# A change to a kernel

A Trainium2 kernel in raw Bass. Each change is traced through the code before it is run; then its result is given, and at the end why.

## The inputs

From the reference program:

~~~python
D_MODEL = 2048
BATCH = 1
SEQ = 256
DEPTH = 1
N_HEADS = 8
N_KV_HEADS = 2
HEAD_DIM = 128
ATTN_WIDTH = N_HEADS * HEAD_DIM
KV_WIDTH = N_KV_HEADS * HEAD_DIM
ROPE_THETA = 500000.0
ROPE_FRACTION = 4
IDX_HEADS = 16
IDX_DIM = 64
TOPK_MAX = 256
Q_BLOCK = 128
POOL_GROUPS = 4
POOL_WINDOWS = (2, 4, 8, 16)
POOL_WIDTH = D_MODEL - ATTN_WIDTH
POOL_GROUP_DIM = POOL_WIDTH // POOL_GROUPS
MIX_WIDTH = ATTN_WIDTH + POOL_WIDTH
N_EXPERT_GROUPS = 4
EXPERTS_PER_GROUP = 8
N_EXPERTS = N_EXPERT_GROUPS * EXPERTS_PER_GROUP
EXPERT_TOPK = 2
D_EXPERT = 512
NORM_EPS = 1e-6
PROJ_SPLITS = (ATTN_WIDTH, KV_WIDTH, KV_WIDTH, IDX_HEADS * IDX_DIM, IDX_DIM, IDX_HEADS, POOL_WIDTH)
PROJ_WIDTH = sum(PROJ_SPLITS)
DEPTH_2 = 2
BLOCK = 128
LRU_WIDTH = 1024
LRU_BLOCKS = 8
LRU_BLOCK_DIM = LRU_WIDTH // LRU_BLOCKS
CONV_WIDTH = 4
LRU_C = 8.0
SWA_Q_HEADS = 16
SWA_KV_HEADS = 2
SWA_HEAD_DIM = 64
SWA_GROUP = SWA_Q_HEADS // SWA_KV_HEADS
SWA_WIDTH = SWA_Q_HEADS * SWA_HEAD_DIM
WINDOW = 128
def setup_inputs(seed=0):
    out = dict(first_inputs(seed))
    for name, value in second_inputs(seed + 1).items():
        if name != "x":
            out[name + "_2"] = value
    return out
def setup_inputs(seed=0):
    import zlib
    import numpy as np
    out = dict(_drawn_inputs(seed))
    spreads = {}
    factors = {'norm1_g': 5.511,
     'q_norm_g': 8.0,
     'k_norm_g': 8.0,
     'pool_scale': 5.719,
     'norm2_g': 3.677,
     'l0_gate_x_b_2': 64.0,
     'l0_gate_a_b_2': 64.0,
     'l0_sinks_2': 7.796,
     'l1_q_norm_2': 8.0,
     'l1_kv_norm_2': 8.0,
     'l1_lambda_q1_2': 21.667,
     'l1_lambda_q2_2': 17.362,
     'l1_subln_2': 36.375,
     'l0_conv_b_2': 3.555}
    for name, (base, spread) in spreads.items():
        noise = np.random.default_rng([zlib.crc32(name.encode()), seed]).standard_normal(out[name].shape)
        drawn = base * np.exp(spread * noise) if base else spread * noise
        out[name] = __import__('jax').numpy.asarray(drawn.astype(out[name].dtype))
    for name, factor in factors.items():
        out[name] = (out[name] * factor).astype(out[name].dtype)
    return out
~~~

## The kernel

This version passes the check below. Parts that the changes do not touch are left out, as marked.

~~~python
from contextlib import ExitStack
import numpy as np
import concourse.bass as bass
from concourse import mybir
ALU = mybir.AluOpType
ACT = mybir.ActivationFunctionType
AX = mybir.AxisListType
F32 = mybir.dt.float32
F32R = mybir.dt.float32r
I32 = mybir.dt.int32
P = 128
D = 2048
S = 256
NT = S // P
KD = D // P
EPS = 1e-6
UNIT = 2048
HALF = UNIT // 2
LAND = (9, 7)
PARTS = 4
SLOTS = 12
NEG = -1.0e38
TAKEN = -3.0e38
N_EXPERTS, N_GROUPS, PER_GROUP, DE = 32, 4, 8, 512
CAP = 32
MAX_TILES = 2 * S // CAP + N_EXPERTS - 1
LAMBDA_INIT = 0.8 - 0.6 * float(np.exp(-0.3))
LRU_C = 8.0
POOL_WINDOWS = (2, 4, 8, 16)
COLS = {}
def _cols():
    at = 0
    for name, n in (("c", 16), ("b_ada", 96), ("norm1_g", 16), ("q_norm_g", 1), ("k_norm_g", 1),
                    ("pool_scale", 8), ("norm2_g", 16), ("gain0", 16), ("gain1", 16), ("gain_f", 16),
                    ("conv_w", 32), ("conv_b", 8), ("gx_b", 8), ("ga_b", 8), ("lam", 8),
                    ("q_norm", 6), ("kv_norm", 4), ("subln", 1), ("sinks", 16), ("dl", 256)):
        COLS[name] = (at, n)
        at += n
    return at
NCOLS = _cols()
CONST = {}
def _const_cols():
    at = 0
    for name, n in (("ident", 128), ("tri", 128), ("rot1", 128), ("rot2", 128), ("rot3", 128),
                    ("cos1", 256), ("sin1", 256), ("cos2", 256), ("sin2", 256), ("cos3", 256),
                    ("sin3", 256), ("causal", 512), ("band", 256), ("icount", 64), ("slot", 128),
                    ("group", 4), ("rev", 8), ("tile", 48), ("cap", 8)):
        CONST[name] = (at, n)
        at += n
    return at
NCONST = _const_cols()
def constants():
    t = np.zeros((P, NCONST), np.float32)
    def put(name, a):
        lo, n = CONST[name]
        t[:, lo:lo + n] = np.asarray(a, np.float32).reshape(P, n)
# ... lines 57 to 62 left out
        rot = np.zeros((P, P))
# ... lines 64 to 85 left out
    put("slot", np.broadcast_to(np.tile(np.arange(CAP), P // CAP)[None], (P, P)))
# ... lines 87 to 91 left out
class Order:
# ... lines 93 to 105 left out
        self.lagged = []
        self.ahead = []
    def add(self, engine, *step):
        assert step not in self.at[engine], step
        self.steps[engine].append(step)
        self.at[engine][step] = len(self.steps[engine])
    def piece(self, key, h, floats, engine, *step):
        if h == 0:
            self.units.append(key)
        self.pieces_of.setdefault(key, []).append(len(self.pieces))
        self.pieces.append((self.units.index(key), h * floats, floats))
        self.freed_by.append((engine, step))
    def will_split_mix(self, name):
        self.ahead += [((name, n), h) for h in range(2) for n in range(2)]
        self.will_split([(name, n) for n in range(2, KD)])
    def will_split(self, keys):
        self.ahead += [(key, h) for key in keys for h in range(2)]
    def load(self, n=1):
        for key, h in self.ahead[:n]:
            q = len(self.halves)
            self.halves.append(len(self.pieces))
            self.halves_of.setdefault(key, []).append(q)
            self.piece(key, h, 6 * P if key[0] == "uq" else HALF, "dve", "lo", q)
            self.add("act", "hi", q)
            self.add("dve", "lo", q)
        del self.ahead[:n]
    def tick(self):
        now, self.lagged = self.lagged, []
        for n, what, x in now:
            if n > 1:
                self.lagged.append((n - 1, what, x))
            else:
                what(x)
    def drain(self):
        while self.lagged:
            self.tick()
    def mix_head(self, name, *groups):
        for n in range(2):
            self.add("pe", "part", (name, n), 0)
            self.last_use[self.halves_of[name, n][0]] = ("part", (name, n), 0)
            self.load()
            self.tick()
        self.drain()
        self.split_mix(name, *groups)
        self.misc.append(("ssum", name))
    def proj(self, x, halves=None, post=None, loads=1, between=None, first=0):
        if halves is None:
            keys = [(*x, 0), (*x, 1)] if x[0] in PAIRS else [x]
            halves = [q for key in keys for q in self.halves_of[key]]
        for i, q in enumerate(halves):
            if i < first:
                continue
            step = ("proj", x) if i == len(halves) - 1 else ("part", x, i)
            self.add("pe", *step)
            self.last_use[q] = step
            if i < len(halves) - 1:
                self.load()
                if between:
                    between()
        self.acc.append(("proj", x))
        self.add("act", "evac", x)
        if x[0] == "wi":
            self.add("pe", "wiT")
            self.misc.append(("wiT",))
            self.add("dve", "wi")
        if post == "res":
            self.add("dve", "res", x)
            self.add("act", "sq", x)
        self.load(loads)
        if between:
            between()
        self.tick()
        if post == "nr":
            self.lagged.append((1, self.norm_head, x))
            self.lagged.append((2, self.norm_tail, x))
            self.lagged.append((3, self.rotate, x))
        if post == "r":
            self.lagged.append((1, self.rotate, x))
        if post == "res":
            self.lagged.append((2, self.sum_squares, x))
    def sum_squares(self, x):
        self.add("pe", "ss", x)
    def norm_input(self, name):
        self.add("dve", "ssum", name)
        self.add("act", "sqrtn", name)
        self.add("dve", "rstd", name)
        self.add("dve", "scaled", name, 0)
        for g in range(4):
            if g < 3:
                self.add("dve", "scaled", name, g + 1)
            for c in range(4 * g, 4 * g + 4):
                self.add("act", "hh", name, c)
                self.add("dve", "hl", name, c)
    def split_mix(self, name, *groups):
        for c in groups:
            self.add("act", "mh", name, c)
            self.add("dve", "ml", name, c)
    def norm_head(self, x):
        self.add("pe", "nrm", x)
        self.misc.append(("nrm", x))
        self.add("dve", "nrm", x)
    def norm_tail(self, x):
        self.add("act", "sqrt", x)
        self.add("dve", "qn", x)
    def rotate(self, x):
        self.add("pe", "rot", x)
        (self.early if x[0] in ("k", "ki", "qi", "q") else self.misc).append(("rot", x))
        self.add("dve", "rot", x)
    def job(self, j):
        self.add("pe", "S", j)
        self.add("dve", "soft", j)
        self.lagged.append((1, self.exponents, j))
        self.lagged.append((2, self.scale, j))
        self.lagged.append((3, self.turn, j))
        self.lagged.append((4, self.values, j))
    def exponents(self, j):
        self.add("act", "exp", j)
    def scale(self, j):
        self.add("dve", "scale", j)
    def turn(self, j):
        self.add("pe", "T", j)
        self.add("act", "pt", j)
    def values(self, j):
        self.add("pe", "O", j)
        self.add("dve", "out", j)
ADA_RATE = 0.85
PAIRS = ("v", "bv", "dv")
def order_a():
# ... lines 234 to 237 left out
    def ada_t(b):
        o.add("pe", "adaT", b)
        o.add("dve", "adaT", b)
    def ada(b, q):
        if q == 1 and ("adaT", b - 1) not in o.at["pe"] and b:
            ada_t(b - 1)
        for h in range(2):
            o.piece(("ada", b, q), h, HALF, "pe", "ada", b, q)
        o.add("pe", "ada", b, q)
        if q == 3:
            o.add("act", "evac", ("ada", b))
# ... lines 249 to 272 left out
    for c in range(KD + 1):
# ... lines 274 to 276 left out
        if c:
            o.add("dve", "hl", "x", c - 1)
    o.load(2)
    left = [(b, q) for b in range(8, 24) for q in range(4)]
    owed = [0.0]
    def between():
        owed[0] += ADA_RATE
        while owed[0] >= 1 and left:
            owed[0] -= 1
            b, q = left.pop(0)
            ada(b, q)
    idx = [(qt, c) for qt in range(2) for c in range(8)]
    for x, post in rest:
        o.proj(x, post=post, between=between)
        if x[0] == "q":
            for _ in range(2):
                i = idx.pop(0)
                o.add("pe", "idx", i)
                o.acc.append(("idx", i))
                o.add("act", "evac", ("idx", i))
                o.add("dve", "idx", i)
    while len(left) % 4:
        ada(*left.pop(0))
    done = 24 - len(left) // 4
    ada_t(done - 1)
    o.add("dve", "topk", 0)
    o.proj(("p", 0))
    o.proj(("p", 1))
    o.tick()
    o.job(0)
    o.proj(("p", 2))
    o.add("dve", "pool", 0)
    o.add("dve", "topk", 1)
    o.proj(("p", 3))
    o.job(1)
    o.add("dve", "pool", 1)
    o.proj(("p", 4))
    o.proj(("p", 5))
    o.job(2)
    o.proj(("p", 6))
    o.add("dve", "pool", 2)
    o.tick()
    o.proj(("p", 7))
    o.job(3)
    o.add("dve", "pool", 3)
    o.tick()
    o.tick()
    for g in range(4):
        for dc in range(2):
            o.add("pe", "pmm", (g, dc))
            o.acc.append(("pmm", (g, dc)))
            o.add("act", "evac", ("pmm", (g, dc)))
    o.split_mix("wo", 2, 3, 0)
    o.mix_head("wo", 1)
    for n in range(KD):
        o.proj(("wo", n), post="res", between=between, first=int(n < 2))
    while left:
        ada(*left.pop(0))
    ada_t(23)
    o.add("dve", "cols")
    o.drain()
    o.add("dve", "ssum", "wo")
    o.add("act", "sqrtn", "wo")
    o.add("dve", "rstd", "wo")
    o.acc.append(("router",))
    for c in range(KD):
# ... lines 343 to 348 left out
    for tt in range(NT):
        for q in range(4):
            o.add("pe", "h2t", (tt, q))
            o.acc.append(("h2t", (tt, q)))
            o.add("act", "evac", ("h2t", (tt, q)))
    o.add("dve", "top1")
    o.add("act", "pexp")
# ... lines 356 to 360 left out
def order_bc():
# ... lines 362 to 365 left out
    o.will_split(ahead)
    o.will_split_mix("wb")
    ahead = [("cq", n) for n in range(6)] + [("ckv", n) for n in range(4)] + [("kr", 0)]
    ahead += [(name, n) for name in ("dk", "dq") for n in range(8)]
    ahead += [("dv", n, h) for n in range(4) for h in range(2)]
    ahead += [(name, n) for name in ("dg", "mg") for n in range(8)]
    ahead += [("uq", 4), ("uq", 5), ("uq", 0), ("uq", 1), ("ukv", 0), ("ukv", 1)]
    ahead += [("uq", 2), ("uq", 3)]
    o.will_split(ahead)
    o.ahead += [(("ukv", n), h) for h in range(2) for n in (2, 3)]
    o.will_split_mix("wc")
    o.misc.append(("ssum", "moe"))
    for n in range(KD):
        o.add("dve", "res", ("moe", n))
        o.add("act", "sq", ("moe", n))
        o.add("pe", "ss", ("moe", n))
    o.load(PARTS)
    o.norm_input("moe")
    for n in range(2):
        o.proj(("bk", n))
    o.proj(("bv", 0))
    for n in range(8):
        o.proj(("bq", n))
    jobs = [("b", g, hh, qt) for g in range(2) for hh in range(2) for qt in range(2)]
    def lru_gates(p):
        for n in (2 * p, 2 * p + 1):
            o.add("pe", "lgate", n)
            if n % 2:
                o.acc.append(("lgate", n))
            o.add("act", "evac", ("lgate", n))
            o.add("dve", "lruA", n)
    def lru_decay(p):
        o.add("act", "lruB", p)
        o.add("dve", "lruC", p)
    def lru_scan(p):
        o.add("act", "lruD", p)
        for n in (2 * p, 2 * p + 1):
            o.add("dve", "lruE", n)
# ... lines 404 to 452 left out
    def dkz(p):
        o.add("dve", "dkz", p)
    def dnorm_squares(p):
        o.add("act", "dsq", p)
    def dnorm_sums(p):
        o.add("pe", "dn", p)
        o.misc.append(("dn", p))
        o.add("dve", "dn", p)
    def dnorm_apply(p):
        o.add("act", "dsqrt", p)
        o.add("dve", "dfin", p)
# ... lines 464 to 478 left out
    def q_up(u):
        for h, c in enumerate((2 * u, 2 * u + 1)):
            o.proj(("qn", c) if c < 8 else ("qr", c - 8), halves=[o.halves_of["uq", u][h]],
                   post=None if c < 8 else "r")
    def kv_up(u):
        for c in (2 * u, 2 * u + 1):
            o.proj(("kn", c), halves=[o.halves_of["ukv", u][0]], loads=c % 2)
        o.proj(("vm", u), halves=[o.halves_of["ukv", u][1]])
# ... lines 487 to 517 left out
A = order_a()
BC = order_bc()
def program(nc, t):
    with ExitStack() as ctx:
        def sb(name, shape, dt=F32):
            return ctx.enter_context(nc.sbuf_tensor(name, shape, dt))
        def sem(name):
            return ctx.enter_context(nc.semaphore(name))
        X = sb("X", [P, KD, S])
        low = sb("low", [P, 48, S])
        cst = sb("cst", [P, NCONST])
        col = sb("col", [P, NCOLS])
        SB = sb("SB", [P, 2, 4, S])
        PTS = sb("PTS", [P, NT, 4, P])
        ones = sb("ones", [P, P])
# ... lines 533 to 540 left out
        def inside(name, shape, dt, kib):
            return nc.alloc_sbuf_tensor_at(name, shape, dt, offset=arena_at + 1024 * kib)
        WH = inside("WH", [P, PARTS, HALF], F32R, 0)
        WL = inside("WL", [P, PARTS, HALF], F32R, 4 * PARTS)
        HH = inside("HH", [P, KD, S], F32R, 8 * PARTS)
        HL = inside("HL", [P, KD, S], F32R, 8 * PARTS + KD)
# ... lines 547 to 550 left out
        def W(a, n=1):
            if a >= 68:
                return high_a[:, a - 68:a - 68 + n, :]
            if a >= 48:
                return high_bc[:, a - 48:a - 48 + n, :]
            assert a + n <= 48
            return low[:, a:a + n, :]
        def K(name, lo=0, n=None):
            at, size = CONST[name]
            return cst[:, at + lo:at + lo + (size - lo if n is None else n)]
        def C(name, lo=0, n=None):
            at, size = COLS[name]
            return col[:, at + lo:at + lo + (size - lo if n is None else n)]
        acc = [ctx.enter_context(nc.psum_tensor(f"acc{i}", [P, 512], F32)) for i in range(2)]
        psS = ctx.enter_context(nc.psum_tensor("psS", [P, 4, S], F32))
        psT = ctx.enter_context(nc.psum_tensor("psT", [P, NT, 4, P], F32))
        psO = ctx.enter_context(nc.psum_tensor("psO", [P, 4, P], F32))
        psM = ctx.enter_context(nc.psum_tensor("psM", [P, 512], F32))
# ... lines 569 to 576 left out
        act_link, dve_link = sem("act_link"), sem("dve_link")
        tile_in = [sem(f"tile_in{i}") for i in range(SLOTS)]
        moe = {n: sem(n) for n in ("pick_ready", "g_full", "g_copied", "gt_full", "xg_ready", "w_used",
                                   "h_copied", "ht_full", "hs_ready", "silu_done", "at_ready", "oe_ready",
                                   "sct_full", "sct_copied", "scj_ready", "scw_ready", "y_full", "y_added",
                                   "j_ready", "pick_half", "weigh_half", "h3_ready")}
        out_done = sem("out_done")
        MIX = 0
        aQ, aK, aV, aQI, aKI, aAD, aKR, aWR, aRT, aT2 = 16, 24, 26, 28, 36, 38, 40, 41, 44, 45
        aPR, aSC, aWK, aRL, aPS, aTM, aSQ, aHT, aWI, aPW, aCB = 28, 46, 68, 70, 70, 70, 74, 76, 76, 16, 78
        mYT, mH2, mGS, mXG, mHS, mOE, mST, mSJ, mSW = 0, 16, 32, 34, 36, 40, 42, 43, 47
        bK, bV, bQ, bGW, bY, bLX, bGI, bGR, bLA, bTH = 16, 20, 22, 30, 38, 46, 48, 50, 52, 54
        cQN, cKN, cVM, cCQ, cCKV, cKR, cDZ, cQR, cOR, cDS = 16, 24, 32, 40, 46, 50, 52, 52, (56, 64), 66
        cDQ, cDK = 16, 24
        dRT, dT2, dTM, dSQ, dHT, dKX = 58, 59, 60, 62, 64, 66
        V_a = W(aV, 2).rearrange("p k (g d) -> p k g d", d=P)
        V_b = W(bV, 2).rearrange("p k (g d) -> p k g d", d=P)
        V_c = W(cVM, 8).rearrange("p a s -> p (a s)").rearrange("p (k h d) -> p k h d", k=NT, d=P)
        PW = W(aPW, 8).rearrange("p a s -> p (a s)").rearrange("p (g k d) -> p g k d", g=4, k=2)
        GW = W(bGW, 8).rearrange("p a s -> p (a s)").rearrange("p (w n d) -> p w n d", w=2, n=8)
        WR = W(aWR, 3).rearrange("p a s -> p (a s)")[:, 0:KD * 36].rearrange("p (k n) -> p k n", n=36)
        AD = W(aAD, 2).rearrange("p a s -> p (a s)")
        cB = W(aCB, 2).rearrange("p a s -> p (a s)").rearrange("p (k m) -> p k m", m=CAP)
        S1, S2 = 0, 1
        cs, g1, g2, sub = small[:, 0:16], small[:, 16:32], small[:, 32:48], small[:, 48:49]
# ... lines 602 to 609 left out
        SG = scr[:, 0:64].rearrange("p (t c) -> p t c", t=NT)
        SG2 = scr[:, 64:128].rearrange("p (t c) -> p t c", t=NT)
        J = scr[:, 128:256]
        SWA_ = scr[:, 256:512].rearrange("p (t c) -> p t c", t=NT)
        H1T = scr[:, 512:640].rearrange("p (c m) -> p c m", m=CAP)
        H3T = scr[:, 640:768].rearrange("p (c m) -> p c m", m=CAP)
        AT = scr[:, 768:896].rearrange("p (c m) -> p c m", m=CAP)
        SL1 = scr[:, 896:1024].rearrange("p (c m) -> p c m", m=CAP)
        ident = K("ident")
        def jobs_of(o):
            return [s[1] for s in o.steps["pe"] if s[0] == "S"]
        def keys_of(j):
            return P * ((j[-1] if isinstance(j, tuple) else j // 2) + 1)
        def qt_of(j):
            return j[-1] if isinstance(j, tuple) else j // 2
        def rot_of(x):
            return {"k": "rot1", "q": "rot1", "ki": "rot2", "qi": "rot2"}.get(x[0], "rot3")
        def rot_chunk(x):
            at = {"k": aK, "q": aQ, "ki": aKR, "qi": aQI, "kr": dKX, "qr": cQR}[x[0]]
            return W(at + x[1])[:, 0, :]
        def scaled_at(c):
            return 60 + c % 8
        def pooled(g):
            return W(aPR + 2 * g, 2)
        rt = W(68, 12).rearrange("p a s -> p (a s)")
        RTS = W(aKR).rearrange("p a s -> p (a s)")
        LG = rt[:, 0:72].rearrange("p (t n) -> p t n", t=NT)
# ... lines 637 to 641 left out
        MM = rt[:, 448:512].rearrange("p (t n) -> p t n", t=NT)
# ... lines 643 to 649 left out
        def M_of(tt):
            return MM[:, tt, :]
        block = ctx.enter_context(nc.Block())
        @block.sync
        def _(sp):
# ... lines 655 to 674 left out
            stream(0, A, t["stream_a"])
            sp.wait_ge(done[0]["pe"], A.at["pe"][("proj", ("wo", KD - 1))])
            for s in range(SLOTS):
                sp.dma_start(ring[:, s, :], (t["w1"], t["w3"], t["w2"])[s // 4][0, s % 4, :, :]).then_inc(tile_in[s], 16)
# ... lines 679 to 696 left out
        def _(pe):
            def needs(k, engine, o, *step):
                pe.wait_ge(done[k][engine], o.at[engine][step])
            def landed(k, o, p):
                pe.wait_ge(unit_in[k][p % LAND[k]], 16 * (p // LAND[k] + 1))
                return land[k][:, p % LAND[k], :]
            def attention(k, o, kind, j, jobs):
                n = jobs.index(j)
                qt, nk = qt_of(j), keys_of(j)
                q = slice(P * qt, P * qt + P)
                if kind == "S":
                    if n:
                        needs(k, "dve", o, "soft", jobs[n - 1])
                    if k == 0:
                        g = j % 2
                        for h in range(4):
                            mm = pe.matmul(psS[:, h, 0:nk], W(aQ + 4 * g + h)[:, 0, q], W(aK + g)[:, 0, 0:nk],
                                           start=True, stop=True)
                    elif j[0] == "b":
                        _, g, hh, _ = j
                        for c in range(2):
                            mm = pe.matmul(psS[:, 2 * c:2 * c + 2, 0:nk], W(bQ + 4 * g + 2 * hh + c)[:, 0, q],
                                           W(bK + 2 * g, 2)[:, :, 0:nk], start=True, stop=True)
                    elif j[0] == "d":
                        needs(k, "dve", o, "dkz", j[1])
                        for c in range(2):
                            mm = pe.matmul(psS[:, 2 * c:2 * c + 2, 0:nk], W(cDQ + 2 * j[1] + c)[:, 0, q],
                                           W(cDZ + 2 * c, 2)[:, :, 0:nk], start=True, stop=True)
                    else:
                        needs(k, "act", o, "evac", ("kn", 4 * j[1] + 3))
                        needs(k, "dve", o, "rot", ("qr", 3))
                        for c in range(4):
                            h = 4 * j[1] + c
                            pe.matmul(psS[:, c, 0:nk], W(cQN + h)[:, 0, q], W(cKN + h)[:, 0, 0:nk],
                                      start=True, stop=False)
                            mm = pe.matmul(psS[:, c, 0:nk], W(cQR + h // 2)[:, 0, q],
                                           W(cKR + h % 2)[:, 0, 0:nk], start=False, stop=True)
                if kind == "T":
                    if k == 0 and n == 0:
# ... lines 736 to 760 left out
            def product(k, o, x, i, bank):
# ... lines 762 to 773 left out
                else:
                    q, rows, cols, wide = o.halves_of[x][i], range(8 * i, 8 * i + 8), slice(0, HALF), False
                    if name in ("wo", "wb", "wc"):
                        rows = range(8 - 8 * i, 16 - 8 * i)
                    last = i == 1
                needs(k, "dve", o, "lo", q)
                wh, wl = (z[:, q % PARTS, cols].rearrange("p (k m) -> p k m", k=len(rows)) for z in (WH, WL))
                terms = [(a, b, c, kk) for kk in range(len(rows)) for a, b, c in ((wh, HH, 0), (wl, HH, 1), (wh, HL, 2))]
                normed = {("k", 0): "x", ("bk", 0): "moe", ("cq", 0): "wb"}.get(x)
                for tt in range(NT if wide else 1):
                    for z, (w, h, term, kk) in enumerate(terms):
                        if normed and term == 0:
                            needs(k, "dve", o, "hl", normed, rows[kk])
                        if x in (("qr", 0), ("kn", 0)) and term == 0:
                            needs(k, "dve", o, "cl", *(("cq", kk) if name == "qr" else ("ckv", kk)))
                        if x in (("wo", 0), ("wb", 0), ("wc", 0)) and term == 0 and kk % 4 == 0:
                            needs(k, "dve", o, "ml", name, rows[kk] // 4)
                        stop = last and z == len(terms) - 1
                        if wide:
                            mm = pe.matmul(bank[:, S * tt:S * tt + S], h[:, rows[kk], P * tt:P * tt + P], w[:, kk, :],
                                           start=(z == 0 and i == 0 and tt == 0), stop=stop, skip_group_check=True)
                        else:
                            mm = pe.matmul(bank[:, 0:S], w[:, kk, :], h[:, rows[kk], :], start=(z == 0 and i == 0), stop=stop)
                mm.then_inc(done[k]["pe"], 1)
            READ = {"wiT": "wi", "routeT": "top1", "ssx": "ssx", "nrm": "nrm", "rot": "rot", "cum": "place", "ssum": "ssum", "dn": "dn"}
            FIRST_SS = {("wo", 0): "wo", ("moe", 0): "moe", ("wb", 0): "wb", ("cq", 0): "cq", ("ckv", 0): "ckv",
                        ("wc", 0): "wc"}
            LAST = {"cq": 5, "ckv": 3}
            def run(k, o):
                jobs = jobs_of(o)
                nr = [s[1] for s in o.steps["pe"] if s[0] == "nrm"]
                def bank_of(step):
                    n = o.acc.index(step)
                    if n >= 2:
                        prev = o.acc[n - 2]
                        needs(k, "act", o, "evac", prev[1] if prev[0] == "proj" else prev)
                    return acc[n % 2]
                def misc_free(item):
                    n = o.misc.index(item)
                    if n:
                        prev = o.misc[n - 1]
                        needs(k, "dve", o, READ[prev[0]], *prev[1:])
                for step in o.steps["pe"]:
# ... lines 817 to 820 left out
                    if what in ("proj", "part"):
                        x = step[1]
                        i = step[2] if what == "part" else {"v": 3, "bv": 3, "dv": 3, "qn": 0, "qr": 0, "kn": 0, "vm": 0}.get(x[0], 1)
                        product(k, o, x, i, bank_of(("proj", x)))
                        continue
# ... lines 826 to 838 left out
                    elif what == "adaT":
                        needs(k, "act", o, "evac", ("ada", step[1]))
                        if step[1]:
                            needs(k, "dve", o, "adaT", step[1] - 1)
# ... lines 843 to 846 left out
                    elif what == "wiT":
                        misc_free(step)
                        needs(k, "act", o, "evac", ("wi", 0))
                        for tt in range(NT):
                            mm = pe.transpose(psM[:, P * tt:P * tt + P], W(aWI)[:, 0, P * tt:P * tt + P], ident)
                    elif what == "ssx":
                        needs(k, "dve", o, "setup")
                        needs(k, "act", o, "sqx")
                        for c in range(KD):
                            mm = pe.matmul(psM[:, 0:S], ones[:, :], W(MIX + c)[:, 0, :], start=(c == 0), stop=(c == KD - 1))
                    elif what == "ss":
                        x = step[1]
                        if x in FIRST_SS:
                            misc_free(("ssum", x[0]))
                        needs(k, "act", o, "evac" if x[0] in ("cq", "ckv") else "sq", x)
                        sq = aSQ if k == 0 else dSQ
                        mm = pe.matmul(psM[:, 0:S], ones[:, :], W(sq + x[1] % 2)[:, 0, :], start=(x[1] == 0),
                                       stop=(x[1] == LAST.get(x[0], KD - 1)))
                    elif what == "nrm":
                        x = step[1]
                        misc_free(step)
                        needs(k, "act", o, "evac", x)
                        mm = pe.matmul(psM[:, 0:S], ones[:, :], W(aSQ + nr.index(x) % 2)[:, 0, :], start=True, stop=True)
                    elif what == "rot":
                        x = step[1]
                        n = o.early.index(step) if step in o.early else None
                        if n == 0:
# ... lines 874 to 880 left out
                        else:
                            needs(k, "act", o, "evac", x)
                        mm = pe.matmul((psM if n is None else bankT[0])[:, 0:S], K(rot_of(x)), rot_chunk(x), start=True, stop=True)
                    elif what == "idx":
                        qt, c = step[1]
                        if c == 0 and qt == 0:
                            needs(k, "dve", o, "rot", ("qi", 7))
                        bank = bank_of(step)
                        nk = P * (qt + 1)
# ... lines 890 to 955 left out
            GS = W(mGS, 2).rearrange("p a s -> p (a s)")
            XG = W(mXG, 2).rearrange("p a s -> p (a s)").rearrange("p (c n m) -> p c n m", c=4, m=CAP)
            HS = W(mHS, 4).rearrange("p (b a) s -> p b (a s)", b=2)
            OE = W(mOE, 2).rearrange("p a s -> p (a s)")
            SJ = W(mSJ, 4)
            SW = W(mSW).rearrange("p a s -> p (a s)").rearrange("p (t c) -> p t c", t=NT)
            H2 = W(mH2, 16).rearrange("p a s -> p (a s)").rearrange("p (t d) -> p t d", t=NT)
            def gather(i):
                pe.wait_ge(moe["pick_ready"], i + 1)
                for tt in range(NT):
                    for n in range(4):
                        mm = pe.matmul(bG[CAP * n:CAP * n + CAP, :], SG[:, tt, :], H2[:, tt, 512 * n:512 * n + 512],
                                       start=(tt == 0), stop=(tt == NT - 1), tile_position=(0, CAP * n))
                mm.then_inc(moe["g_full"], 1)
            def gather_t(i):
                pe.wait_ge(moe["g_copied"], i + 1)
                for c in range(4):
                    mm = pe.transpose(bGT[:, P * c:P * c + P], GS[:, P * c:P * c + P], ident)
                mm.then_inc(moe["gt_full"], 1)
            def spread(i):
                pe.wait_ge(moe["scw_ready"], i + 1)
                for tt in range(NT):
                    mm = pe.transpose(bG[:, P * tt:P * tt + P], SW[:, tt, :], ident)
                mm.then_inc(moe["sct_full"], 1)
            def scatter(i):
                pe.wait_ge(moe["oe_ready"], i + 1)
                pe.wait_ge(moe["scj_ready"], i + 1)
                for m in range(8):
                    c, half = m // 2, m % 2
                    pe.wait_ge(moe["y_added"], i * 8 + m + 1)
                    pe.matmul(ybank[m % 2], OE[:, P * c:P * c + P], SJ[:, 2 * half:2 * half + 2, :],
                              start=True, stop=True).then_inc(moe["y_full"], 1)
# ... lines 988 to 1022 left out
        def _(act):
            link = [0]
            def then(ins):
                link[0] += 1
                ins.then_inc(act_link, 1)
                act.wait_ge(act_link, link[0])
            def run(k, o):
# ... lines 1030 to 1033 left out
                def needs(engine, *step):
                    act.wait_ge(done[k][engine], o.at[engine][step])
                def evac(x):
                    item = ("proj", x) if ("proj", x) in o.at["pe"] else (*x, 3) if x[0] == "ada" else x
                    bank = None if x[0] == "ada" else psM if item not in o.acc else acc[o.acc.index(item) % 2]
# ... lines 1039 to 1121 left out
                for step in o.steps["act"]:
# ... lines 1123 to 1159 left out
                    elif what == "ch":
                        _, name, c = step
                        if c == 0:
                            needs("pe", "proj", ("mg", 7))
                            needs("dve", "cqn" if name == "cq" else "ckvn")
                        src, at = (cCQ, 0) if name == "cq" else (cCKV, 6)
                        ins = act.activation(HH[:, at + c, :], W(src + c)[:, 0, :], ACT.Copy)
                    elif what == "silu":
# ... lines 1168 to 1180 left out
                        ins = act.activation(W(aRT)[:, 0, :], W(aRT)[:, 0, :], ACT.Sqrt)
                    elif what == "sqrtn":
                        needs("dve", "ssum", step[1])
                        r = W(aRT if k == 0 else dRT)[:, 0, :]
                        ins = act.activation(r, r, ACT.Sqrt)
                    elif what == "sq":
                        x = step[1]
                        n = x[1]
                        needs("dve", "res", x)
                        if n >= 2:
                            needs("pe", "ss", (x[0], n - 2))
                        sq = aSQ if k == 0 else dSQ
                        if n == KD - 2:
                            act.activation(small[:, 201:202], ones[:, 0:1], ACT.Sqrt)
                        ins = act.activation(W(sq + n % 2)[:, 0, :], X[:, n, :], ACT.Square)
                    elif what == "exp":
                        j = step[1]
                        n, nk = jobs.index(j), keys_of(j)
                        needs("dve", "soft", j)
                        st = jst[:, n % 2, :, :]
                        for h in range(4):
                            s = SB[:, n % 2, h, 0:nk]
                            ins = act.activation(s, s, ACT.Exp, bias=st[:, 1, h:h + 1], accum_out=st[:, 2, h:h + 1])
                        if k and j[0] == "b":
# ... lines 1205 to 1250 left out
            GS = W(mGS, 2).rearrange("p a s -> p (a s)")
            XG = W(mXG, 2).rearrange("p a s -> p (a s)")
            HS = W(mHS, 4).rearrange("p (b a) s -> p b (a s)", b=2)
            OE = W(mOE, 2).rearrange("p a s -> p (a s)")
            ST = W(mST).rearrange("p a s -> p (a s)")
            def copy_gather(i, first=False):
                act.wait_ge(moe["g_full"], i + 1)
                if not first:
                    act.wait_ge(moe["gt_full"], i)
                act.activation(GS, acc[0][:, :], ACT.Copy).then_inc(moe["g_copied"], 1)
            def copy_inputs(i):
                act.wait_ge(moe["gt_full"], i + 1)
                act.activation(XG, acc[1][:, :], ACT.Copy).then_inc(moe["xg_ready"], 1)
# ... lines 1264 to 1284 left out
        def _(dve):
            link = [0]
            def then(ins):
                link[0] += 1
                ins.then_inc(dve_link, 1)
                dve.wait_ge(dve_link, link[0])
            def shifted_add(out, a, d):
                dve.tensor_copy(out[:, :, 0:d], a[:, :, 0:d])
                then(dve.tensor_tensor(out[:, :, d:S], a[:, :, d:S], a[:, :, 0:S - d], ALU.add))
            def first_max(x, m, key, one, n, lead):
                then(dve.tensor_tensor(key, x, m[:, :, None].to_broadcast([P, NT, n]), ALU.is_equal))
                then(dve.tensor_tensor(key, key, lead[:, None, :].to_broadcast([P, NT, n]), ALU.mult))
                then(dve.tensor_reduce(r1[:, 7, :], key, AX.X, ALU.max))
                then(dve.tensor_tensor(one, key, r1[:, 7, :][:, :, None].to_broadcast([P, NT, n]), ALU.is_equal))
            def run(k, o):
# ... lines 1300 to 1302 left out
                RT = W(aRT if k == 0 else dRT)[:, 0, :]
                T2 = W(aT2 if k == 0 else dT2)[:, 0, :]
                def needs(engine, *step):
                    dve.wait_ge(done[k][engine], o.at[engine][step])
# ... lines 1307 to 1352 left out
                def attention_out(j):
                    n, qt = jobs.index(j), qt_of(j)
                    q = slice(P * qt, P * qt + P)
                    needs("pe", "O", j)
                    if k == 0:
                        return dve.tensor_copy(W(MIX + 4 * (j % 2), 4)[:, :, q], psO[:, :, :])
                    if j[0] == "b":
                        for half in range(2):
                            r = slice(64 * half, 64 * half + 64)
                            mix = W(MIX + 8 + 4 * j[1] + 2 * j[2], 2)[r, :, q]
                            ins = dve.tensor_tensor(mix, psO[r, half:4:2, :], mix, ALU.mult)
                        return ins
                    if j[0] == "d":
                        return dve.tensor_copy(W(cOR[j[1] % 2], 2)[:, :, q], psO[:, 0:2, :])
                    mix = W(MIX + 4 * j[1], 4)[:, :, q]
                    return dve.tensor_tensor(mix, psO[:, :, :], mix, ALU.mult)
                def rms(n, width):
                    return dve.tensor_scalar(RT, psM[:, 0:S], 1.0 / width, EPS, ALU.mult, ALU.add)
                for step in o.steps["dve"]:
# ... lines 1372 to 1473 left out
                    elif what == "topk":
# ... lines 1475 to 1478 left out
                        for r in range(8):
                            m8 = top[:, 8 * (r % 2):8 * (r % 2) + 8]
                            then(dve.max(m8, wk))
                            then(dve.match_replace(wk, m8, wk, TAKEN))
                        mb = W(aSC + qt)[:, 0, 0:nk]
                        then(dve.tensor_scalar(mb, wk, 2 * NEG, NEG, ALU.is_gt, ALU.mult))
                        ins = dve.tensor_tensor(mb, mb, causal, ALU.add)
                    elif what == "pool":
                        g = step[1]
                        win = POOL_WINDOWS[g]
                        p = W(aPR + 2 * g, 2)
                        needs("act", "evac", ("p", 2 * g + 1))
                        a, b = W(aPS, 2), W(aPS + 2, 2)
                        shifted_add(a, p, 1)
                        d = 2
# ... lines 1494 to 1500 left out
                        ins = dve.tensor_tensor(p, b, p, ALU.subtract)
                    elif what == "soft":
                        ins = softmax_head(step[1])
                    elif what == "scale":
                        ins = softmax_tail(step[1])
                    elif what == "out":
                        ins = attention_out(step[1])
                    elif what == "res":
                        name, n = step[1]
                        if name == "moe":
                            ins = dve.scalar_tensor_tensor(out=X[:, n, :], in0=W(mYT + n)[:, 0, :], scalar=gt2[:, n:n + 1],
                                                           in1=X[:, n, :], op0=ALU.mult, op1=ALU.add)
                        else:
                            needs("act", "evac", step[1])
                            tm = W((aTM if k == 0 else dTM) + n % 2)[:, 0, :]
                            ins = dve.tensor_tensor(X[:, n, :], X[:, n, :], tm, ALU.add)
                    elif what == "ssum":
                        name = step[1]
                        width = {"cq": 768, "ckv": 512}.get(name, D)
                        needs("pe", "ss", (name, width // P - 1))
                        ins = rms(0, width)
                    elif what == "rstd":
                        needs("act", "sqrtn", step[1])
                        if step[1] == "moe":
                            dve.memset(W(bK, 4), 0.0)
                        if step[1] == "wb":
                            dve.memset(W(cDZ, 4), 0.0)
                            dve.memset(W(cKR, 2), 0.0)
                        ins = dve.reciprocal(RT, RT)
                    elif what == "h":
                        _, name, c = step
                        if c >= 2:
                            needs("act", "hh", name, c - 2)
                        ins = dve.tensor_scalar(W(aHT + c % 2)[:, 0, :], W(MIX + c)[:, 0, :], g1[:, c:c + 1], sh1[:, c:c + 1],
                                                ALU.mult, ALU.add)
                    elif what in ("h2", "final"):
                        g = g2 if what == "h2" else C("gain_f")
# ... lines 1538 to 1540 left out
                    elif what in ("cqn", "ckvn"):
                        name = what[:-1]
                        needs("act", "sqrtn", name)
                        then(dve.reciprocal(RT, RT))
                        g, at, n = (C("q_norm"), cCQ, 6) if name == "cq" else (C("kv_norm"), cCKV, 4)
                        for c in range(n):
                            z = W(at + c)[:, 0, :]
                            ins = dve.scalar_tensor_tensor(out=z, in0=z, scalar=g[:, c:c + 1], in1=RT,
                                                           op0=ALU.mult, op1=ALU.mult)
                    elif what == "top1":
                        needs("pe", "routeT")
                        then(dve.tensor_copy(rt[:, 0:72], psM[:, 0:72]))
                        gl = LG[:, :, 0:4]
                        then(dve.tensor_reduce(r1[:, 0, :], gl, AX.X, ALU.max))
# ... lines 1555 to 1701 left out
            OE = W(mOE, 2).rearrange("p a s -> p (a s)")
            ST = W(mST).rearrange("p a s -> p (a s)")
            SJ = W(mSJ, 4)
            SW = W(mSW).rearrange("p a s -> p (a s)").rearrange("p (t c) -> p t c", t=NT)
            YT = W(mYT, 16)
# ... lines 1707 to 1716 left out
            def pick(i, first=False):
                dve.wait_ge(moe["j_ready"], i + 1)
                if not first:
                    dve.wait_ge(moe["g_full"], i)
                for tt in range(NT):
                    dve.tensor_scalar(SG2[:, tt, :], J[:, 0:CAP], slot(0, tt), None, ALU.is_equal)
                    ins = dve.tensor_scalar(SG[:, tt, :], J[:, 0:CAP], slot(1, tt), None, ALU.is_equal)
                ins.then_inc(moe["pick_half"], 1)
                dve.wait_ge(moe["pick_half"], i + 1)
                dve.tensor_tensor(SG, SG, SG2, ALU.add).then_inc(moe["pick_ready"], 1)
            def weigh(i, first=False):
                if not first:
                    dve.wait_ge(moe["sct_full"], i)
                for tt in range(NT):
                    dve.tensor_scalar(SWA_[:, tt, :], J, slot(0, tt), weight(0, tt), ALU.is_equal, ALU.mult)
                    ins = dve.tensor_scalar(SW[:, tt, :], J, slot(1, tt), weight(1, tt), ALU.is_equal, ALU.mult)
                ins.then_inc(moe["weigh_half"], 1)
                dve.wait_ge(moe["weigh_half"], i + 1)
                dve.tensor_tensor(SW, SW, SWA_, ALU.add).then_inc(moe["scw_ready"], 1)
                dve.wait_ge(moe["scw_ready"], i + 1)
                dve.tensor_scalar(J, J, float(CAP), None, ALU.add).then_inc(moe["j_ready"], 1)
            def add_out(m, i):
                c, half = m // 2, m % 2
                y = YT[:, 8 * half + c:8 * half + c + 5:4, :]
                src = [psM, acc[1]][m % 2][:, :].rearrange("p (a s) -> p a s", a=2)
                dve.wait_ge(moe["y_full"], i * 8 + m + 1)
                dve.tensor_tensor(y, src, y, ALU.add).then_inc(moe["y_added"], 1)
# ... lines 1744 to 1771 left out
def _unit(w):
    k, n = w.shape
    return w.reshape(k // P, P, n).transpose(1, 0, 2).reshape(P, -1)
def _stream(order, part):
    out = np.zeros((len(order.units), P, UNIT), np.float32)
    for u, key in enumerate(order.units):
        a = part(key)
        out[u, :, 0:a.shape[1]] = a
    return out
def kernel(**inputs):
# ... lines 1782 to 1792 left out
    def twice(w):
        return np.concatenate([w, w], axis=1)
    def part_a(key):
# ... lines 1796 to 1803 left out
        if name == "wi":
            return _unit(np.tile(w_in[:, off["wi"]:off["wi"] + 16], (1, 8)))
# ... lines 1806 to 1832 left out
    def column(v):
        return v.reshape(-1, P).T
    def rows(v):
        return np.broadcast_to(v.reshape(1, -1), (P, v.size))
# ... lines 1837 to 1862 left out
    t = {k: nc.dram_tensor(f"in_{k}", v.shape, F32, kind="ExternalInput").ap() for k, v in arrays.items()}
    t["out"] = nc.dram_tensor("out_0", (P, KD, S), F32, kind="ExternalOutput").ap()
# ... lines 1865 to 1868 left out
~~~

## The check

Each version is built for the chip and then run in the instruction-level simulator with its race detector on. The run must end, and the outputs must be finite and agree with the reference within bounds. A version can fail by a data race, a semaphore race, a deadlock, NaN or inf, wrong values, a read of memory that it has not written, or a refusal by the build. The simulator fills memory that was never written with NaN and refuses most reads of bytes that still belong to an earlier tile.

## Change 1, to the kernel above

~~~diff
--- before.py
+++ after.py
@@ -182,7 +182,12 @@
         if post == "r":
             self.lagged.append((1, self.rotate, x))
         if post == "res":
-            self.lagged.append((2, self.sum_squares, x))
+            self.lagged.append((1, self.add_squares, x))
+    def add_squares(self, x):
+        if x[1]:
+            self.add("dve", "sqsum", x)
+        if x[1] == KD - 1:
+            self.sum_squares(x)
     def sum_squares(self, x):
         self.add("pe", "ss", x)
     def norm_input(self, name):
@@ -302,15 +307,14 @@
     o.add("dve", "topk", 0)
     o.proj(("p", 0))
     o.proj(("p", 1))
-    o.tick()
     o.job(0)
     o.proj(("p", 2))
     o.add("dve", "pool", 0)
-    o.add("dve", "topk", 1)
     o.proj(("p", 3))
     o.job(1)
     o.add("dve", "pool", 1)
     o.proj(("p", 4))
+    o.add("dve", "topk", 1)
     o.proj(("p", 5))
     o.job(2)
     o.proj(("p", 6))
@@ -374,13 +378,15 @@
     o.will_split(ahead)
     o.ahead += [(("ukv", n), h) for h in range(2) for n in (2, 3)]
     o.will_split_mix("wc")
+    o.load(1)
     o.misc.append(("ssum", "moe"))
     for n in range(KD):
         o.add("dve", "res", ("moe", n))
         o.add("act", "sq", ("moe", n))
         o.add("pe", "ss", ("moe", n))
-    o.load(PARTS)
+    o.load(1)
     o.norm_input("moe")
+    o.load(2)
     for n in range(2):
         o.proj(("bk", n))
     o.proj(("bv", 0))
@@ -583,12 +589,12 @@
         out_done = sem("out_done")
         MIX = 0
         aQ, aK, aV, aQI, aKI, aAD, aKR, aWR, aRT, aT2 = 16, 24, 26, 28, 36, 38, 40, 41, 44, 45
-        aPR, aSC, aWK, aRL, aPS, aTM, aSQ, aHT, aWI, aPW, aCB = 28, 46, 68, 70, 70, 70, 74, 76, 76, 16, 78
+        aPR, aSC, aWK, aRL, aPS, aTM, aSQ, aHT, aWI, aPW, aCB, aSA = 28, 46, 68, 70, 70, 70, 74, 76, 76, 16, 78, 77
         mYT, mH2, mGS, mXG, mHS, mOE, mST, mSJ, mSW = 0, 16, 32, 34, 36, 40, 42, 43, 47
         bK, bV, bQ, bGW, bY, bLX, bGI, bGR, bLA, bTH = 16, 20, 22, 30, 38, 46, 48, 50, 52, 54
         cQN, cKN, cVM, cCQ, cCKV, cKR, cDZ, cQR, cOR, cDS = 16, 24, 32, 40, 46, 50, 52, 52, (56, 64), 66
         cDQ, cDK = 16, 24
-        dRT, dT2, dTM, dSQ, dHT, dKX = 58, 59, 60, 62, 64, 66
+        dRT, dT2, dTM, dSQ, dSA, dKX = 58, 59, 60, 62, 64, 66
         V_a = W(aV, 2).rearrange("p k (g d) -> p k g d", d=P)
         V_b = W(bV, 2).rearrange("p k (g d) -> p k g d", d=P)
         V_c = W(cVM, 8).rearrange("p a s -> p (a s)").rearrange("p (k h d) -> p k h d", k=NT, d=P)
@@ -796,8 +802,7 @@
                             mm = pe.matmul(bank[:, 0:S], w[:, kk, :], h[:, rows[kk], :], start=(z == 0 and i == 0), stop=stop)
                 mm.then_inc(done[k]["pe"], 1)
             READ = {"wiT": "wi", "routeT": "top1", "ssx": "ssx", "nrm": "nrm", "rot": "rot", "cum": "place", "ssum": "ssum", "dn": "dn"}
-            FIRST_SS = {("wo", 0): "wo", ("moe", 0): "moe", ("wb", 0): "wb", ("cq", 0): "cq", ("ckv", 0): "ckv",
-                        ("wc", 0): "wc"}
+            FIRST_SS = (("wo", KD - 1), ("moe", 0), ("wb", KD - 1), ("cq", 0), ("ckv", 0), ("wc", KD - 1))
             LAST = {"cq": 5, "ckv": 3}
             def run(k, o):
                 jobs = jobs_of(o)
@@ -858,10 +863,13 @@
                         x = step[1]
                         if x in FIRST_SS:
                             misc_free(("ssum", x[0]))
-                        needs(k, "act", o, "evac" if x[0] in ("cq", "ckv") else "sq", x)
-                        sq = aSQ if k == 0 else dSQ
-                        mm = pe.matmul(psM[:, 0:S], ones[:, :], W(sq + x[1] % 2)[:, 0, :], start=(x[1] == 0),
-                                       stop=(x[1] == LAST.get(x[0], KD - 1)))
+                        sq = W((aSQ if k == 0 else dSQ) + x[1] % 2)[:, 0, :]
+                        if x[0] in ("wo", "wb", "wc"):
+                            needs(k, "dve", o, "sqsum", x)
+                            sq = W(aSA if k == 0 else dSA)[:, 0, :]
+                        else:
+                            needs(k, "act", o, "sq" if x[0] == "moe" else "evac", x)
+                        mm = pe.matmul(psM[:, 0:S], ones[:, :], sq, start=(x in FIRST_SS), stop=(x[1] == LAST.get(x[0], KD - 1)))
                     elif what == "nrm":
                         x = step[1]
                         misc_free(step)
@@ -1187,12 +1195,17 @@
                         x = step[1]
                         n = x[1]
                         needs("dve", "res", x)
-                        if n >= 2:
-                            needs("pe", "ss", (x[0], n - 2))
-                        sq = aSQ if k == 0 else dSQ
+                        sq = W((aSQ if k == 0 else dSQ) + n % 2)[:, 0, :]
+                        if x[0] == "moe":
+                            if n >= 2:
+                                needs("pe", "ss", (x[0], n - 2))
+                        elif n == 0:
+                            sq = W(aSA if k == 0 else dSA)[:, 0, :]
+                        elif n >= 3:
+                            needs("dve", "sqsum", (x[0], n - 2))
                         if n == KD - 2:
                             act.activation(small[:, 201:202], ones[:, 0:1], ACT.Sqrt)
-                        ins = act.activation(W(sq + n % 2)[:, 0, :], X[:, n, :], ACT.Square)
+                        ins = act.activation(sq, X[:, n, :], ACT.Square)
                     elif what == "exp":
                         j = step[1]
                         n, nk = jobs.index(j), keys_of(j)
@@ -1507,6 +1520,11 @@
                         ins = attention_out(step[1])
                     elif what == "res":
                         name, n = step[1]
+                        if step[1] == ("moe", 0):
+                            dve.memset(W(bK, 4), 0.0)
+                        if step[1] == ("wb", 0):
+                            dve.memset(W(cDZ, 4), 0.0)
+                            dve.memset(W(cKR, 2), 0.0)
                         if name == "moe":
                             ins = dve.scalar_tensor_tensor(out=X[:, n, :], in0=W(mYT + n)[:, 0, :], scalar=gt2[:, n:n + 1],
                                                            in1=X[:, n, :], op0=ALU.mult, op1=ALU.add)
@@ -1514,6 +1532,11 @@
                             needs("act", "evac", step[1])
                             tm = W((aTM if k == 0 else dTM) + n % 2)[:, 0, :]
                             ins = dve.tensor_tensor(X[:, n, :], X[:, n, :], tm, ALU.add)
+                    elif what == "sqsum":
+                        x = step[1]
+                        needs("act", "sq", x)
+                        total = W(aSA if k == 0 else dSA)[:, 0, :]
+                        ins = dve.tensor_tensor(total, total, W((aSQ if k == 0 else dSQ) + x[1] % 2)[:, 0, :], ALU.add)
                     elif what == "ssum":
                         name = step[1]
                         width = {"cq": 768, "ckv": 512}.get(name, D)
@@ -1521,11 +1544,6 @@
                         ins = rms(0, width)
                     elif what == "rstd":
                         needs("act", "sqrtn", step[1])
-                        if step[1] == "moe":
-                            dve.memset(W(bK, 4), 0.0)
-                        if step[1] == "wb":
-                            dve.memset(W(cDZ, 4), 0.0)
-                            dve.memset(W(cKR, 2), 0.0)
                         ins = dve.reciprocal(RT, RT)
                     elif what == "h":
                         _, name, c = step
~~~

### Trace

1. The diff, hunk by hunk.
- `proj`: post "res" now lags `add_squares` by 1 instead of `sum_squares` by 2. `add_squares` adds DVE "sqsum" for n≥1 and one PE "ss" at n=15.
- `order_a`: one `o.tick()` before `o.job(0)` is removed, and `topk 1` moves from after `pool 0` to after `("p", 4)`.
- `order_bc`: `o.load(PARTS)` is split into 1, 1 and 2 around the moe squares and `norm_input`.
- Addresses: aSA=77 is new, and dSA=64 takes dHT's name slot.
- PE "ss": wo/wb/wc read chunk SA once, into psM; `FIRST_SS` becomes a tuple.
- ACT "sq": n=0 writes SA, and the waits change.
- DVE: memsets of bK, cDZ and cKR move from "rstd" to the first "res". "sqsum" is new.

2. Bytes of SA in pass A. Does chunk 77 hold anything live? It is aHT+1, used by "h" for odd c, and it lies inside `rt` (68..79). The "h" uses belong to the input norm. `sq ("wo",0)` waits for `res ("wo",0)`, far later on DVE. `top1` writes only `rt[:, 0:72]`, after the wo norm. Free in the printed lines.

3. Bytes of dSA=64. `scaled_at(c)` covers 60..67, so c=4 and c=12 use 64, and cOR[1] is 64..65. In wb, the scaled writes follow "ssum", which needs `ss ("wb",15)`, the read of the total. In wc, the d jobs' outputs are consumed before the mix reaches `proj ("wc",0)`. No printed line uses dHT; lines 1538 to 1540 are left out. No conflict is visible.

4. ACT "sq" slots. n=0 writes SA. n=1 writes sq+1, n=2 writes sq+0 (first use), n=3 writes sq+1 after `sqsum 1`, n=4 writes sq+0 after `sqsum 2`, and n=15 writes sq+1 after `sqsum 13`. Each overwrite follows its reader. `sqsum 1` needs `sq 1`, which is behind `sq 0` on ACT's FIFO. The slots are sound.

5. "ss" once per group. `x in FIRST_SS` holds at n=15 for wo/wb/wc, so start=True, and `stop` compares 15 with KD-1, also True. `misc_free(("ssum", name))` fires there. For moe, cq and ckv, start falls at 0 as before. "ssum" waits `ss (name, 15)`, which exists. The PSUM group is closed correctly.

6. Moved memsets. bK=16..19 lies inside mH2=16..31, which `gather` reads. DVE's last `add_out` waits on y_full of the last tile, and that scatter follows its gather on PE, so the reads are over. cKR=50..51 and cDZ=52..55 overlay bGR, bLA and bTH. On DVE `res ("wb",0)` comes after `lruE`; the memsets stand before its own `evac` wait. Writers of the new names come after the norm. In order.

7. Loads in BC. One half, then the squares, then one, then `norm_input`, then two: four before `proj ("bk",0)`, filling PARTS=4. PE needs `lo` of those halves, and no squares step names a wait on them in the printed lines. No cycle appears.

8. Accumulation on DVE: is `sqsum n` ordered before `sqsum n+1`, which reads the same total? The step's printed lines wait only on `sq x`. `sq n+1` waits on `sqsum n-1`. Mid-run a path exists: ACT runs `sq n+1` (after `sqsum n-1`), then `hi q`, and if "lo" waits for that `hi q`, `sqsum n` is ordered behind `sqsum n-1`. Near the end of wc no loads need remain. There DVE has `sqsum 14` then `sqsum 15`, and the latter waits `sq 15`, which proves only `sqsum 13`. The Trainium skill says that on VectorE the DRAIN does not make a same-engine read-after-write safe without a semaphore. The code itself uses `then` for such pairs. A general self-wait could sit in left-out lines 1372 onward, so this remains open.

9. The removed `o.tick()`. A "nr" projection puts `norm_head`, `norm_tail` and `rotate` at lags 1, 2 and 3. The `rest` list is left out. If it ends with ("q",7), its ticks before were: p0 runs the head, p1 the tail, and the bare tick the rotate. Three ticks stood exactly there. Now `rotate(("q",7))` runs in the tick of `proj ("p",2)`, after `job(0)` has added `S 0` and `soft 0`.

10. Who needs q7? `S 1` has g = 1 % 2 = 1 and reads `W(aQ + 4 * g + h)`, h=3: chunk aQ+7. Its only printed wait is `needs(k, "dve", o, "soft", jobs[n - 1])`, that is `soft 0`. Before, DVE order was rot q7, soft 0, so the wait covered the write. Now it is soft 0, rot q7, so `done["dve"]` reaching `soft 0` says nothing of rot q7.

11. Do other PE waits between close it? After PE's `rot q7` come the two halves of p3 and `S 1`. They wait `act evac ("p",1)` through `bank_of`, and `lo` of p3's halves. With any lead of two halves or more, the last of those loads is at the end of `proj ("p",2)` at the latest, before its tick, hence before rot q7 on DVE. `T 0`, which might wait for the shared early bank, runs after `S 1`: its lag is three and `S 1` is added after two ticks. `pool 0` also follows on DVE, but PE waits for it later. Nothing printed orders DVE's write of chunk aQ+7 with PE's read.

12. `topk 1` moved. It writes aSC+1=47 and works in aWK+1=69, while pools use 70..73. It still precedes `job(2)`, the first with qt=1, on DVE. Sound.

13. Weighing. The squares rewrite has correct slots, flags and arithmetic, with one same-engine dependence left to unseen waits. The earlier and stronger risk is the lost tick: `S 1` against rot q7, unordered by any printed line provided q ends the left-out `rest`, which the exact three ticks suggest. Both faults are data races, and the q7 one would be met first. The forecast is a data race, with doubt from the left-out list.

Verdict before the run: it fails with a data race (chance of passing: 36 in 100).

### Result

The version failed with a data race.

~~~text
RaceCondition: Single-core race (core 0)
READ(low) without proper synchronization with prior op WRITE(low) which is DVE instruction #305, but this READ is only synchronized with DVE instructions through #301.
Prior Instruction I-16095 : DVE TensorTensor out=[dt.float32@low_set+5888:[[12288, 128], [1, 256]]] in=[dt.float32@low_set+5888:[[12288, 128], [1, 256]], dt.float32@cst_set+640:[[3204, 128], [1, 256]]] op=AluOpType.mult  update:S[dve_link]++1
Current Instruction I-3337 :  PE Matmult out=[dt.float32@psS_set+768:[[1024, 128], [1, 128]]] in=[dt.float32@low_set+6400:[[12288, 128], [1, 128]], dt.float32@low_set+5888:[[12288, 128], [1, 128]]] start_tensor_calc=True stop_tensor_calc=True tile_size=(128, 128) tile_position=(0, 0)  update:S[pe_done0]++1
~~~

## Trying a fix

Steps 9 to 11 found it. The read, `low_set+6400` and `low_set+5888` into `psS_set+768`, is `S 1` at h=3 taking chunks 25 and 23. The write, DVE #305, multiplies chunk 23 by `cos1`; the read is synchronized only through #301. `S 1` lacks a wait for that rotation. Step 8 leaves open whether there is a like gap in `sqsum`.

~~~diff
--- before.py
+++ after.py
@@ -716,4 +716,6 @@
                     if k == 0:
                         g = j % 2
+                        if g:
+                            needs(k, "dve", o, "rot", ("q", 7))
                         for h in range(4):
                             mm = pe.matmul(psS[:, h, 0:nk], W(aQ + 4 * g + h)[:, 0, q], W(aK + g)[:, 0, 0:nk],
@@ -1536,4 +1538,6 @@
                         x = step[1]
                         needs("act", "sq", x)
+                        if x[1] > 1:
+                            needs("dve", "sqsum", (x[0], x[1] - 1))
                         total = W(aSA if k == 0 else dSA)[:, 0, :]
                         ins = dve.tensor_tensor(total, total, W((aSQ if k == 0 else dSQ) + x[1] % 2)[:, 0, :], ALU.add)
~~~

`S 1` now waits for the DVE step that finishes chunk 23. PE issues its own part of that rotation in the tick of `("p", 2)`, before `S 1`, so no cycle forms. Each later `sqsum` waits for the preceding one, an earlier DVE step, and cannot block itself. No count changes. The remaining risk is a hidden fault in left-out lines, such as the first early load in BC or the moved memsets. A pass is likely. Chance of passing: 77 in 100.

The patched version passed the check.

The run confirms that the message's pair is ordered; the patched version was not run on a chip. The `S 1` wait cures the fault and gives up only the overlap of `S 1` with the end of that rotation. No run tested the `sqsum` wait alone, so its need is not proven. The forecast places PE's part of the rotation by the left-out `rest`. `S 0` names no DVE wait of its own for chunks aQ to aQ+3; it leans on earlier waits of PE, such as those for "lo" in `product`, and the passing run reported no race there.

## Why change 1 failed

The deciding rule is in the Trainium skill's architecture overview: engines run independently, and unsynchronised access to the same memory is a real hazard. A wait for `soft 0` does not cover what DVE does after it. Before the change the bare `o.tick()` put the rotation of `("q", 7)` ahead of `soft 0`, so that wait protected the read. A chip could read an unrotated or half-rotated q7 (not run).

The trace in hindsight. The forecast was right, for the right cause. Steps 9 to 11 decided it.

Step 2 is false in "`top1` writes only `rt[:, 0:72]`": the printed lines also write `r1[:, 0, :]`, and the rest is left out. Step 13 states "Both faults are data races" as a fact, where step 8 had left the `sqsum` one open. The message shows only the q7 race, and the patched version orders both at once, so the runs do not settle the other, nor does either run settle it for a chip.

The result bears out the guess in step 9 that `rest` ends with `("q", 7)`, at least that its rotation fell behind what `S 1` waited for. Steps 3, 6 and 7, and the load lead in step 11, rested partly on left-out lines.

To carry over. When a change removes or moves a tick of a lagged schedule, recount which lagged steps now fall behind the step whose completion another engine used as its only wait for them.
